# A change to a kernel

A Trainium2 kernel in Tile. Each change is traced through the code before it is run; then its result is given, and at the end why.

## The inputs

From the reference program:

~~~python
D_MODEL = 1024
BATCH = 1
SEQ = 1024
DEPTH = 2
N_MIXERS = 2
SSD_D_INNER = 2 * D_MODEL
SSD_HEAD_DIM = 64
SSD_N_HEADS = SSD_D_INNER // SSD_HEAD_DIM
SSD_N_GROUPS = 4
SSD_HEADS_PER_GROUP = SSD_N_HEADS // SSD_N_GROUPS
SSD_D_STATE = 128
SSD_D_CONV = 4
SSD_CHUNK = 128
SSD_CONV_DIM = SSD_D_INNER + 2 * SSD_N_GROUPS * SSD_D_STATE
SSD_D_IN_PROJ = SSD_D_INNER + SSD_CONV_DIM + SSD_N_HEADS
ATT_HEAD_DIM = 64
ATT_HEADS_PER_GROUP = 8
ATT_PATTERNS = ((128, 1), (512, 4), (2048, 16))
ATT_N_GROUPS = len(ATT_PATTERNS)
ATT_QKV_DIM = ATT_N_GROUPS * 3 * ATT_HEADS_PER_GROUP * ATT_HEAD_DIM
ATT_OUT_DIM = ATT_HEADS_PER_GROUP * ATT_HEAD_DIM
ROPE_THETA = 500000.0
ROPE_DIM = ATT_HEAD_DIM // 4
MOE_N_GROUPS = 4
MOE_EXPERTS_PER_GROUP = 8
MOE_N_EXPERTS = MOE_N_GROUPS * MOE_EXPERTS_PER_GROUP
MOE_TOP_K = 2
MOE_HIDDEN = 512
MOE_BLOCK = 128
DEEPNORM_ALPHA = (2 * DEPTH) ** 0.25
DEEPNORM_BETA = (8 * DEPTH) ** -0.25
LN_EPS = 1e-5
RMS_EPS = 1e-5
NEG_INF = -1e30
~~~

The reference program's inputs, by name, type and shape:

~~~text
x: float32 [1, 1024, 1024]
positions: int32 [1, 1024]
ssd_w_in: float32 [1, 1024, 5152]
ssd_conv_w: float32 [1, 4, 3072]
ssd_conv_b: float32 [1, 3072]
ssd_dt_bias: float32 [1, 32]
ssd_a_log: float32 [1, 32]
ssd_d: float32 [1, 32]
ssd_norm_w: float32 [1, 2048]
ssd_w_out: float32 [1, 2048, 1024]
attn_w_qkv: float32 [1, 1024, 4608]
attn_w_o: float32 [1, 512, 1024]
ln_g: float32 [2, 2, 1024]
ln_b: float32 [2, 2, 1024]
moe_w_router_group: float32 [2, 1024, 4]
moe_b_router_group: float32 [2, 4]
moe_w_router_expert: float32 [2, 1024, 32]
moe_b_router_expert: float32 [2, 32]
moe_w_gate: float32 [2, 32, 1024, 512]
moe_w_up: float32 [2, 32, 1024, 512]
moe_w_down: float32 [2, 32, 512, 1024]
~~~

## The kernel

This version passes the check below. Parts that the changes do not touch are left out, as marked.

~~~python
import math
from contextlib import ExitStack
import numpy as np
import concourse.bass as bass
import concourse.tile as tile
from concourse import mybir
from concourse.masks import make_identity
from concourse._compat import with_exitstack
F32 = mybir.dt.float32
F32R = mybir.dt.float32r
I32 = mybir.dt.int32
BF = mybir.dt.bfloat16
AF = mybir.ActivationFunctionType
ALU = mybir.AluOpType
AX = mybir.AxisListType
PSUM = bass.MemoryType.PSUM
DRAM = bass.MemoryType.DRAM
P = 128
D = 1024
T = 1024
NT = T // P
KD = D // P
NH = 32
INNER = 2048
CONVD = 3072
ALPHA = 4.0 ** 0.25
EPS = 1e-5
LAG = 2
ATT_LAT = 1000
SCAN_LAT = 4500
LAST_LAT = 4000
OVER = 8
C_FIN = 2
C_TAIL = 1
A_FIN = 0
A_TAIL = 1
def dap(ap, off, dims):
    return bass.AP(tensor=ap.tensor, offset=ap.offset + off, ap=[list(d) for d in dims])
def token_rows(ap, run, width, per=1, base=0):
    t0, step = run
    return dap(ap, t0 * per * width + base, [[step * per * width, P], [1, width]])
def behind(tc, *insts):
    ctx = ExitStack()
    for i in insts:
        ctx.enter_context(tc.issue_after(i.ins))
    return ctx
class Pools:
    def __init__(self, rest, **names):
        self.rest, self.names = rest, names
    def tile(self, shape, dtype, name, **kw):
        return self.names.get(name, self.rest).tile(shape, dtype, name=name, **kw)
class Threads:
    def __init__(self):
        self.now, self.live = 0.0, []
    def add(self, gen, rank):
        at = sum(it[3] <= rank for it in self.live)
        self.live.insert(at, [gen, self.now, None, rank])
    def run(self):
        while self.live:
            best = None
            for it in self.live:
# ... lines 62 to 67 left out
                if best is None or it[1] < best[1]:
                    best = it
            assert best is not None, "every thread waits"
            self.now = max(self.now, best[1])
            try:
# ... lines 73 to 81 left out
class Common:
    def __init__(self, nc, pool):
        self.ident = pool.tile([P, P], F32, name="ident")
        make_identity(nc, self.ident)
        self.ones = pool.tile([P, P], F32, name="ones")
        nc.gpsimd.memset(self.ones, 1.0)
        self.ones_b = pool.tile([P, P], BF, name="ones_b")
        nc.gpsimd.memset(self.ones_b, 1.0)
        self.striu_b = pool.tile([P, P], BF, name="striu_b")
        nc.gpsimd.affine_select(out=self.striu_b, in_=self.ones_b, compare_op=ALU.is_gt, fill=0.0, base=0,
                                pattern=[[1, P]], channel_multiplier=-1)
        self.down = pool.tile([P, 12], F32, name="down")
        nc.gpsimd.iota(self.down[:, 0:4], pattern=[[-1, 4]], base=4, channel_multiplier=0,
                       allow_small_or_imprecise_dtypes=True)
        nc.gpsimd.iota(self.down[:, 4:12], pattern=[[-1, 8]], base=8, channel_multiplier=0,
                       allow_small_or_imprecise_dtypes=True)
        self.mhalf = pool.tile([P, 1], F32, name="mhalf")
        nc.gpsimd.memset(self.mhalf, -0.5)
        self.iotap = pool.tile([P, P], F32, name="iotap")
        nc.gpsimd.iota(self.iotap, pattern=[[1, P]], base=0, channel_multiplier=0,
                       allow_small_or_imprecise_dtypes=True)
        self.iota = self.iotap[:, 0:32]
        self.triu = pool.tile([P, P], F32, name="triu")
        nc.gpsimd.affine_select(out=self.triu, in_=self.ones, compare_op=ALU.is_ge, fill=0.0, base=0,
                                pattern=[[1, P]], channel_multiplier=-1)
def split(nc, hi, lo, src):
    return nc.scalar.activation(hi, src, AF.Copy), nc.vector.tensor_sub(lo, src, hi.bitcast(F32))
def mm3(nc, out, sh, sl, mh, ml, first, last):
    nc.tensor.matmul(out, lhsT=sh, rhs=mh, start=first, stop=False)
    nc.tensor.matmul(out, lhsT=sh, rhs=ml, start=False, stop=False)
    nc.tensor.matmul(out, lhsT=sl, rhs=mh, start=False, stop=last)
def layer_norm(nc, cm, pool, dst, src, g, b, last=False):
    st = pool.tile([P, 2, 6], F32, name="ln_st", bufs=2)
    for i in range(2):
        nc.vector.bn_stats(st[:, i, :], src[:, i * 512:(i + 1) * 512])
    mv = pool.tile([P, 4], F32, name="ln_mv", bufs=2)
    nc.vector.bn_aggr(mv[:, 0:2], st.rearrange("p a b -> p (a b)"))
    nc.vector.tensor_scalar(mv[:, 2:3], mv[:, 1:2], EPS, None, op0=ALU.add)
    nc.gpsimd.tensor_tensor(mv[:, 3:4], mv[:, 2:3], cm.mhalf, op=ALU.pow)
    if last:
        nc.vector.scalar_tensor_tensor(src, src, mv[:, 0:1], g, op0=ALU.subtract, op1=ALU.mult)
        nc.vector.scalar_tensor_tensor(dst, src, mv[:, 3:4], b, op0=ALU.mult, op1=ALU.add)
        return
    nc.vector.scalar_tensor_tensor(mv[:, 2:3], mv[:, 0:1], -1.0, mv[:, 3:4], op0=ALU.mult, op1=ALU.mult)
    nc.scalar.activation(src, src, AF.Identity, scale=mv[:, 3:4], bias=mv[:, 2:3])
    nc.vector.tensor_mul(src, src, g)
    nc.gpsimd.tensor_tensor(dst, src, b, op=ALU.add)
def ssd_phase(tc, cm, x, w_in, conv_w, conv_b, dt_bias, a_log, d_skip, norm_w, w_out, ln_g, ln_b, router):
# ... lines 130 to 134 left out
    with ctx:
        cp = ctx.enter_context(tc.tile_pool(name="a_const", bufs=1, reuse_waits="tile"))
        lp = ctx.enter_context(tc.tile_pool(name="a_late", bufs=2, reuse_waits="tile"))
        ep = ctx.enter_context(tc.tile_pool(name="a_early", bufs=2, reuse_waits="tile"))
        sp = ctx.enter_context(tc.tile_pool(name="a_scan", bufs=2, reuse_waits="tile"))
        sp = Pools(sp, **{n: lp for n in "acc yh yl rs rstd ln_st ln_mv".split()},
                   **{n: ep for n in "BT CT xs zs cv_t cv_v".split()})
        wp = Pools(ep, xth=lp, xtl=lp)
        dr = ctx.enter_context(tc.tile_pool(name="a_dram", bufs=1, space=DRAM))
        ps = ctx.enter_context(tc.tile_pool(name="a_ps", bufs=1, reuse_waits="tile", space=PSUM))
        def pmm(shape, name="mm", bufs=3):
            return ps.tile(shape, F32, name=name, bufs=bufs)
        cw = cp.tile([P, P], F32, name="cw")
        rows = sp.tile([P, P], F32, name="cv_t", bufs=2)
# ... lines 149 to 154 left out
        rows2 = sp.tile([16, P], F32, name="cv_t", bufs=2)
        nc.sync.dma_start(rows2, norm_w.rearrange("(t p) -> t p", p=P))
        nwt = cp.tile([P, 16], F32, name="nwt")
# ... lines 158 to 160 left out
        dtb = cp.tile([P, NH], F32, name="dtb")
        nc.gpsimd.dma_start(dtb, dap(dt_bias, 0, [[0, P], [1, NH]]))
        av = cp.tile([P, NH], F32, name="av")
# ... lines 164 to 166 left out
        dful = cp.tile([P, 16], F32, name="dful")
        for s in range(2):
            nc.gpsimd.dma_start(dful[64 * s:64 * s + 64], dap(d_skip, s, [[0, 64], [2, 16]]))
        onesm = cp.tile([P, P], F32, name="onesm")
        nc.vector.memset(onesm, 1.0 / 512)
        lng = cp.tile([P, D], F32, name="lng")
        nc.gpsimd.dma_start(lng, dap(ln_g, 0, [[0, P], [1, D]]))
        lnb = cp.tile([P, D], F32, name="lnb")
        nc.gpsimd.dma_start(lnb, dap(ln_b, 0, [[0, P], [1, D]]))
        wdr = sp.tile([P, KD, NH], F32, name="cv_v", bufs=2)
        nc.sync.dma_start(wdr, w_in[:, 5120:5152].rearrange("(k p) n -> p k n", p=P))
        wdh = cp.tile([P, KD, NH], F32R, name="wdh")
        wdl = cp.tile([P, KD, NH], F32R, name="wdl")
        split(nc, wdh, wdl, wdr)
        carry = cp.tile([P, 24, 3], F32, name="carry")
        H = [cp.tile([P, 512], F32, name=f"H{g}") for g in range(4)]
        st = {}
        def prep(h):
            xh = wp.tile([P, KD, 512], F32R, name="xth", bufs=1)
            xl = wp.tile([P, KD, 512], F32R, name="xtl", bufs=1)
            st["x", h] = (xh, xl)
            for c in range(4):
                xt = sp.tile([P, D], F32, name="E", bufs=2)
                nc.sync.dma_start(xt, x[(4 * h + c) * P:(4 * h + c + 1) * P, :])
                for q in range(2):
                    pt = pmm([P, 4, P], "tr", 1)
# ... lines 193 to 197 left out
        def times(h):
# ... lines 199 to 203 left out
            dT = sp.tile([NH, 512], F32, name="cv_v", bufs=2)
# ... lines 205 to 209 left out
            def small(name, **kw):
                return sp.tile(N4, F32, name=name, **kw)
            w4 = sp.tile([P, 4, 4, NH], F32, name="cv_t", bufs=2)
# ... lines 213 to 244 left out
            csT = sp.tile([P, 2, P], F32, name="cv_v", bufs=2)
            nc.vector.tensor_copy(csT[:, 0], pt[:, :P])
            nc.scalar.activation(csT[:, 1], pt[:, :P], AF.Exp)
            csd = dr.tile([P, 2, P], F32, name=f"csd{h}")
            nc.sync.dma_start(csd, csT)
            st["dt", h] = (dt, cs, dec, dte, csd)
        def load(src):
            wr = wp.tile([P, src.shape[0] // P, src.shape[1]], F32, name="wr", bufs=3)
            nc.sync.dma_start(wr, src.rearrange("(k p) n -> p k n", p=P))
            return wr
        def wsplit(wr):
            wh = wp.tile(list(wr.shape), F32R, name="wh", bufs=2)
            wl = wp.tile(list(wr.shape), F32R, name="wl", bufs=2)
            split(nc, wh, wl, wr)
            return wh, wl
        def scaled(g, ns):
            wr = load(w_out[512 * g:512 * g + 512, ns])
            for k in range(4):
                nc.gpsimd.tensor_scalar(wr[:, k, :], wr[:, k, :], nwt[:, 4 * g + k:4 * g + k + 1], 1.0,
                                        op0=ALU.mult, op1=ALU.mult)
            return wr
        def ftile(h, w):
            xh, xl = st["x", h]
            wh, wl = w
            pz = pmm([P, 512])
            for k in range(KD):
                mm3(nc, pz, wh[:, k, :], wl[:, k, :], xh[:, k, :], xl[:, k, :], k == 0, k == KD - 1)
            return pz
        def conv_unit(h, f, dst, w):
            pz = ftile(h, w)
            v = sp.tile([P, 512], F32, name="cv_v", bufs=2)
# ... lines 276 to 285 left out
            t = sp.tile([P, 512], F32, name="cv_t", bufs=2)
            nc.scalar.activation(t, v, AF.Tanh)
            y = sp.tile([P, 512], F32, name=dst, bufs=8 if dst == "xs" else 2)
            nc.vector.scalar_tensor_tensor(y, t, 1.0, v, op0=ALU.add, op1=ALU.mult)
            return y
        def z_unit(h, g, f, w):
            pz = ftile(h, w)
            t = sp.tile([P, 512], F32, name="cv_t", bufs=2)
            nc.scalar.activation(t, pz, AF.Tanh, scale=0.5)
            z = sp.tile([P, 512], F32, name="zs", bufs=2)
            nc.vector.scalar_tensor_tensor(z, t, 1.0, pz, op0=ALU.add, op1=ALU.mult)
            zd = dr.tile([P, 512], F32, name=f"zd{h}_{g}_{f}")
            nc.sync.dma_start(zd, z)
            return zd
        acc = {}
        def out_unit(h, g, n, w):
            ns = slice(n * 256, (n + 1) * 256)
            wh, wl = w
            for c in range(4):
                yh, yl, rstd = st["y", h, g][c]
                if g == 0 and n == 0:
                    acc[h, c] = sp.tile([P, D], F32, name="acc", bufs=4)
# ... lines 308 to 330 left out
            def raw(i):
                if i >= len(gemms):
                    return None
                u = gemms[i]
                if u[0] == "out":
                    return scaled(u[2], slice(u[3] * 256, u[3] * 256 + 256))
                c0 = 512 * u[2] + u[3] * P if u[0] == "z" else INNER + u[3] * P
                return load(w_in[:, c0:c0 + P])
# ... lines 339 to 376 left out
        def scan(h, g, lat):
            yield lambda: ("g", h, g) in st and ("dt", h) in st
            B, C, *X = st["c", h, g]
            Z = st["z", h, g]
            dt, cs, dec, dte, csd = st["dt", h]
            gh = slice(8 * g, 8 * g + 8)
            Y = st["y", h, g]
            Bt = sp.tile([P, 4, P], F32, name="Bt", bufs=2)
# ... lines 385 to 388 left out
            S = {}
            def front(c):
                cc = slice(c * P, (c + 1) * P)
                E = sp.tile([P, 8, P], F32, name="E", bufs=2)
                o = (c * NH + 8 * g) * 2 * P
                nc.sync.dma_start(E, dap(csd, o, [[0, P], [2 * P, 8], [1, P]]))
                ecs = sp.tile([P, 4, P], F32, name="ecs", bufs=2)
# ... lines 396 to 398 left out
                zc = sp.tile([P, 4, P], F32, name="zc", bufs=2)
# ... lines 400 to 406 left out
                xr = sp.tile([P, 8, 64], F32, name="xr", bufs=2)
                nc.vector.tensor_tensor(xr, px.rearrange("p f (s q) -> p (f s) q", s=2),
                                        dt[:, c, gh, None].to_broadcast([P, 8, 64]), op=ALU.mult)
                cb = sp.tile([P, P], F32, name="cb", bufs=2)
                nc.vector.tensor_mul(cb, pcb, cm.triu)
                xrd = None
                if not (h == 1 and c == 3):
                    xrd = sp.tile([P, 8, 64], F32, name="xrd", bufs=2)
# ... lines 415 to 421 left out
            def middle(c):
# ... lines 423 to 428 left out
                if not first:
                    pyo = pmm([P, 4, P], "yo", 1)
                    for f in range(4):
                        nc.tensor.matmul(pyo[:, f, :], lhsT=H[g][:, f * P:(f + 1) * P], rhs=C[:, cc],
                                         start=True, stop=True)
                pyd = pmm([P, 4, P], "yd", 1)
                for e in range(8):
                    nc.tensor.matmul(pyd[64 * (e % 2):64 * (e % 2) + 64, e // 2, :], lhsT=xr[:, e, :],
                                     rhs=E[:, e, :], start=True, stop=True)
                if first:
                    nc.vector.tensor_copy(H[g], pst)
                elif xrd is not None:
                    H3 = H[g].rearrange("p (e q) -> p e q", e=8)
                    nc.gpsimd.tensor_tensor(H3, H3, dec[:, c, gh, None].to_broadcast([P, 8, 64]), op=ALU.mult)
                    nc.vector.tensor_tensor(H[g], H[g], pst, op=ALU.add)
                y = sp.tile([P, 4, P], F32, name="y", bufs=2)
                if not first:
                    y2 = sp.tile([P, 4, P], F32, name="y2", bufs=2)
                    nc.vector.tensor_tensor(y2, pyo, ecs, op=ALU.mult)
                for f in range(4):
                    nc.vector.scalar_tensor_tensor(y[:, f, :], X[f][:, cc], dful[:, 4 * g + f:4 * g + f + 1],
                                                   pyd[:, f, :], op0=ALU.mult, op1=ALU.add)
                if not first:
                    nc.gpsimd.tensor_tensor(y, y, y2, op=ALU.add)
                nc.vector.tensor_mul(y, y, zc)
                sq = sp.tile([P, 4, P], F32, name="sq", bufs=1)
# ... lines 455 to 457 left out
                yh = sp.tile([P, 4, P], F32R, name="yh", bufs=5)
                yl = sp.tile([P, 4, P], F32R, name="yl", bufs=5)
                split(nc, yh, yl, y)
                S[c] = yh, yl, sq
            def back(c):
                yh, yl, sq = S.pop(c)
                pr = pmm([P, 1], "sm", 1)
                nc.tensor.matmul(pr, lhsT=sq[:, 0], rhs=onesm[:, 0:1], start=True, stop=True)
                rs = sp.tile([P, 1], F32, name="rs", bufs=2)
                nc.scalar.activation(rs, pr, AF.Copy, bias=4 * EPS)
                rstd = sp.tile([P, 1], F32, name="rstd", bufs=10)
                nc.gpsimd.tensor_tensor(rstd, rs, cm.mhalf, op=ALU.pow)
                Y.append((yh, yl, rstd))
            front(0)
            yield 1000, lat
# ... lines 473 to 480 left out
        def done(h, c):
            a = acc[h, c]
            layer_norm(nc, cm, sp, a, a, lng, lnb, h == 1)
            yield 0, 7000
            yield from st["emit"](4 * h + c, a, lambda: sp.tile([P, 4, P], F32, name="yh", bufs=5),
                                  lambda: pmm([P, 4, P], "tr", 1), lambda s: pmm(s, "sm", 1), cp)
        def last_weights():
            wh = wp.tile([P, 4, D], F32R, name="xth", bufs=1)
            wl = wp.tile([P, 4, D], F32R, name="xtl", bufs=1)
            for n in range(4):
                ns = slice(n * 256, (n + 1) * 256)
                split(nc, wh[:, :, ns], wl[:, :, ns], scaled(3, ns))
            return wh, wl
        def last(c, wh, wl):
            yield lambda: len(st["y", 1, 3]) > c and "streamed" in st
            yh, yl, rstd = st["y", 1, 3][c]
            for n in range(2):
                ns = slice(n * 512, (n + 1) * 512)
                po = pmm([P, 512])
                for k in range(4):
                    mm3(nc, po, yh[:, k, :], yl[:, k, :], wh[:, k, ns], wl[:, k, ns], k == 0, k == 3)
                a = acc[1, c][:, ns]
                nc.vector.scalar_tensor_tensor(a, po, rstd, a, op0=ALU.mult, op1=ALU.add)
                yield 2600, 0
            yield from done(1, c)
        threads = Threads()
        def scans():
            for h in range(2):
                for g in range(4):
                    if (h, g) == (1, 3):
                        yield lambda: ("g", 1, 3) in st
                        w = last_weights()
                        for c in range(4):
                            threads.add(last(c, *w), A_TAIL)
                    yield from scan(h, g, SCAN_LAT if (h, g) != (1, 3) else LAST_LAT)
        threads.add(scans(), 1)
        threads.add(stream(), 2)
        threads.run()
class Router:
    def __init__(self, tc, cm, pool, keep, dram, layer, runs, w_rg, b_rg, w_re, b_re):
        nc = tc.nc
        self.tc, self.nc, self.cm, self.pool, self.runs = tc, nc, cm, pool, runs
        wr = pool.tile([P, KD, 36], F32, name=f"rw{layer}")
# ... lines 524 to 527 left out
        self.bias = pool.tile([P, 36], F32, name=f"rb{layer}")
        nc.sync.dma_start(self.bias[:, 0:4], dap(b_rg, 0, [[0, P], [1, 4]]))
        nc.sync.dma_start(self.bias[:, 4:36], dap(b_re, 0, [[0, P], [1, 32]]))
        self.lg = pool.tile([P, NT, 36], F32, name=f"lg{layer}")
        self.gates = keep.tile([P, 2, NT], F32, name=f"gates{layer}")
        self.X = dram.tile([T, D], F32, name=f"X{layer}")
        self.rid = pool.tile([P, NT, 2], F32, name=f"rid{layer}")
        for i, (t0, step) in enumerate(runs):
            nc.gpsimd.iota(self.rid[:, i, :], pattern=[[1, 2]], base=2 * t0 + 1, channel_multiplier=2 * step,
                           allow_small_or_imprecise_dtypes=True)
        self.acc = pool.tile([P, 32], F32, name=f"acc{layer}")
        self.key = pool.tile([P, 2, NT], F32, name=f"key{layer}")
        self.prefix = pool.tile([P, 9, 32], BF, name=f"prefix{layer}")
        nc.gpsimd.memset(self.prefix[:, 0, :], 0.0)
    def tile(self, i, a, half, pt, pl):
        nc = self.nc
        nc.sync.dma_start(token_rows(self.X, self.runs[i], D), a)
        hs = []
        for q in range(2):
            p = pt()
            for k in range(4):
                nc.tensor.transpose(p[:, k, :], a[:, (4 * q + k) * P:(4 * q + k + 1) * P], self.cm.ident)
            h = half()
            if q or i > 3:
                nc.scalar.activation(h, p, AF.Copy)
            else:
                nc.vector.tensor_copy(h, p)
            hs.append(h)
        yield 900, 1500
        lg = pl([P, 36])
        for k in range(KD):
            nc.tensor.matmul(lg, lhsT=hs[k // 4][:, k % 4, :], rhs=self.w[:, k, :], start=k == 0, stop=k == KD - 1)
        nc.vector.tensor_tensor(self.lg[:, i, :], lg, self.bias, op=ALU.add)
        yield 1700, 6000
    def group(self, i0, n, tmp, half, pp):
        nc, cm = self.nc, self.cm
        V = nc.vector
# ... lines 565 to 567 left out
        def t(*s):
            cnt[0] += 1
            return tmp.tile([P, 4, *s], F32, name=f"r{cnt[0]}", bufs=1)[:, :n]
        def b4(a, m):
            return a[:, :, None].to_broadcast([P, n, m])
        def first(vals, mx, down, m):
            k = t(m)
            V.tensor_tensor(k, vals, b4(mx, m), op=ALU.is_equal)
            V.tensor_tensor(k, k, down[:, None, :].to_broadcast([P, n, m]), op=ALU.mult)
            mk = t()
            V.tensor_reduce(mk, k, axis=AX.X, op=ALU.max)
            V.tensor_tensor(k, k, b4(mk, m), op=ALU.is_equal)
            return k
# ... lines 581 to 595 left out
        A = []
# ... lines 597 to 601 left out
        Ab = tmp.tile([P, 4, 32], BF, name="rAb", bufs=1)[:, :n]
        V.tensor_tensor(Ab, A[0], A[1], op=ALU.add)
# ... lines 604 to 606 left out
        pos = pp([P, n, 32])
        nc.tensor.matmul(pos, lhsT=cm.striu_b, rhs=Ab, start=True, stop=False)
        nc.tensor.matmul(pos, lhsT=cm.ones_b, rhs=self.prefix[:, i0:i0 + n, :], start=False, stop=True)
        oc, R = [], []
        for k in range(2):
# ... lines 612 to 626 left out
        if i0:
            V.tensor_tensor(self.acc, self.acc, pr, op=ALU.add)
        else:
            V.tensor_copy(self.acc, pr)
        for k in range(2):
            V.tensor_tensor(A[k], A[k], pi, op=ALU.mult)
# ... lines 633 to 658 left out
    def overflow(self, tmp, pp):
        nc, cm, V = self.nc, self.cm, self.nc.vector
        pc = pp([32, 2])
        nc.tensor.matmul(pc[:, 0:1], lhsT=self.prefix[:, 8, :], rhs=cm.ones_b[:, 0:1], start=True, stop=True)
        ex = tmp.tile([32, 1], F32, name="ov_ex", bufs=1)
        gt = tmp.tile([32, 7], F32, name="ov_gt", bufs=1)
        V.tensor_scalar(gt, cm.iota[0:32, 1:8], 128.0, None, op0=ALU.mult)
        V.tensor_tensor(gt, gt, pc[:, 0:1].to_broadcast([32, 7]), op=ALU.is_lt)
        V.tensor_reduce(ex, gt, axis=AX.X, op=ALU.add)
        pc2 = pp([32, 2])
        nc.tensor.matmul(pc2[:, 0:1], lhsT=cm.triu[0:32, 0:32], rhs=ex, start=True, stop=True)
        M = tmp.tile([32, 33], F32, name="ov_m", bufs=1)
        V.tensor_tensor(M[:, 0:16], cm.iota[0:32, 0:16], pc2[:, 0:1].to_broadcast([32, 16]), op=ALU.is_ge)
        V.tensor_tensor(M[:, 16:32], M[:, 0:16], ex.to_broadcast([32, 16]), op=ALU.mult)
        V.tensor_copy(M[:, 32:33], ex)
        pr = pp([P, 33])
        nc.tensor.matmul(pr, lhsT=cm.ones[0:32, :], rhs=M, start=True, stop=True)
        tab = self.pool.tile([P, 34], I32, name="ov_tab")
        V.tensor_scalar(tab[:, 0:16], pr[:, 0:16], 31.0, None, op0=ALU.min)
        V.tensor_copy(tab[:, 32:33], pr[:, 32:33])
        V.tensor_scalar(tab[:, 33:34], pr[:, 32:33], 1.0, 0.0, op0=ALU.subtract, op1=ALU.max)
        base = self.pool.tile([P, 16], F32, name="ov_base")
        V.scalar_tensor_tensor(base, pr[:, 16:32], -1.0, cm.iota[:, 1:17], op0=ALU.mult, op1=ALU.add)
        V.scalar_tensor_tensor(base, pr[:, 0:16], 8.0, base, op0=ALU.mult, op1=ALU.add)
        V.tensor_scalar(base, base, 128.0, None, op0=ALU.mult)
        return tab, base
    def rows(self, dst, tok, acc, tmp):
        V = self.nc.vector
        V.tensor_scalar(tmp, acc, 0.0, 2.0 * T + 1, op0=ALU.is_equal, op1=ALU.mult)
        V.scalar_tensor_tensor(dst, tmp, -1.0, acc, op0=ALU.add, op1=ALU.add)
        V.tensor_single_scalar(tok, dst, 1, op=ALU.arith_shift_right)
class Moe:
    def __init__(self, tc, cm, rt, layer, w_gate, w_up, w_down, ln_g, ln_b):
        self.tc, self.cm, self.rt, self.layer = tc, cm, rt, layer
        self.w_gate, self.w_up, self.w_down, self.ln_g, self.ln_b = w_gate, w_up, w_down, ln_g, ln_b
        self.scope = ExitStack()
    def run(self, extra=lambda tmp: None):
# ... lines 696 to 698 left out
        self.kp = kp = self.scope.enter_context(tc.tile_pool(name=f"m_keep{self.layer}", bufs=1, reuse_waits="tile",
                                                             side="right"))
        dr = self.scope.enter_context(tc.tile_pool(name=f"m_dram{self.layer}", bufs=1, space=DRAM))
        ctx = ExitStack()
        sp = ctx.enter_context(tc.tile_pool(name="m_s", bufs=2, reuse_waits="tile"))
        hp = ctx.enter_context(tc.tile_pool(name="m_h", bufs=3, reuse_waits="tile"))
        wp = ctx.enter_context(tc.tile_pool(name="m_w", bufs=6, reuse_waits="tile"))
        ps = ctx.enter_context(tc.tile_pool(name="m_ps", bufs=2, reuse_waits="tile", space=PSUM))
        self.Y = Y = dr.tile([2 * T, D], F32, name="Y")
        G = [sp.tile([P, D], F32, name=f"G{i}", bufs=1) for i in range(2)]
        self.yt = lambda: kp.tile([P, D], F32, name="yt", bufs=3)
        spare = [0]
        def raw(src, small=False, **kw):
            if small:
                n = ("yt", "lng", "yt", "lnb", "yt")[spare[0] % 5]
                wr = kp.tile([P, 1024], F32, name=n, bufs=3 if n == "yt" else 1)
                spare[0] += 1
            else:
                wr = wp.tile([P, 2048], F32, name="wr")
            if kw:
                nc.gpsimd.memset(wr, 0.0)
            self.last_load = nc.sync.dma_start(wr.rearrange("p (k n) -> p k n", n=src.shape[-1]), src, **kw)
            return wr
        def weights(src, wr, to=None):
            if isinstance(wr, tuple):
                return wr
            wh, wl = to or [hp.tile(list(wr.shape), F32R, name=n) for n in ("wh", "wl")]
            split(nc, wh, wl, wr)
            n = src.shape[-1]
            return wh.rearrange("p (k n) -> p k n", n=n), wl.rearrange("p (k n) -> p k n", n=n)
        def gather(g, tok):
            nc.gpsimd.indirect_dma_start(out=g, out_offset=None, in_=rt.X[:, :],
                                         in_offset=bass.IndirectOffsetOnAxis(ap=tok, axis=0),
                                         bounds_check=T - 1, oob_is_err=False)
        def parts(wg, wu, wd, m=4):
            up = [w.rearrange("(p k) n -> p k n", k=KD)[:, q:q + m, :] for w in (wg, wu) for q in range(0, KD, m)]
            m //= 2
            down = [wd.rearrange("(k p) n -> p k n", p=P)[:, q:q + m, :] for q in range(0, 4, m)]
            return list(zip(up, [None] * len(up))), list(zip(down, [None] * len(down)))
        def up(g, pieces, first=False):
            g = g.rearrange("t (p k) -> t k p", k=KD)
            xh = sp.tile([P, KD, P], F32R, name="xh")
            xl = sp.tile([P, KD, P], F32R, name="xl")
            for q in range(2):
                pt = ps.tile([P, 4, P], F32, name="tr")
# ... lines 744 to 746 left out
            pg = [ps.tile([P, 512], F32, name="gu") for _ in range(2)]
# ... lines 748 to 755 left out
            h = sp.tile([P, 512], F32, name="h")
# ... lines 757 to 759 left out
        def down(h, pieces, row):
            pt = ps.tile([P, 4, P], F32, name="tr")
            for k in range(4):
                nc.tensor.transpose(pt[:, k, :], h[:, k * P:(k + 1) * P], cm.ident)
            hh = sp.tile([P, 4, P], F32R, name="hh")
            hl = sp.tile([P, 4, P], F32R, name="hl")
            split(nc, hh, hl, pt)
            p = [ps.tile([P, 512], F32, name="dn") for _ in range(2)]
# ... lines 768 to 775 left out
            y = sp.tile([P, D], F32, name="y")
# ... lines 777 to 782 left out
        def load(pieces, *slots, **kw):
            for i in slots:
                pieces[i] = (pieces[i][0], raw(pieces[i][0], **kw))
        def place(v, names=("ov_row", "ov_tok")):
            key = sp.tile([P, 2 * NT], F32, name="ov_key", bufs=1)
            nc.vector.tensor_tensor(key, rt.key.rearrange("p k i -> p (k i)"), base[:, v].to_broadcast([P, 2 * NT]),
                                    op=ALU.subtract)
            pr = ps.tile([P, 1], F32, name="tr")
            for j in range(0, 2 * NT, 4):
                oc = sp.tile([P, 4, P], F32, name="h")
# ... lines 793 to 798 left out
            row, tok = [sp.tile([P, 1], I32, name=n, bufs=1) for n in names]
            rt.rows(row, tok, pr, sp.tile([P, 1], F32, name="ov_f", bufs=1))
            return row, tok
        def of_expert(e):
            return [w[bass.ds(e, 1)].rearrange("o a b -> (o a) b") for w in (w_gate, w_up, w_down)]
# ... lines 804 to 808 left out
        for i in range(2):
            U[0][i] = (U[0][i][0], weights(*U[0][i], [kp.tile([P, 2048], F32R, name=f"pre{2 * i + z}") for z in range(2)]))
        load(U[1], 0, 1)
        tab, base = rt.overflow(sp, lambda s: ps.tile(s, F32, name="tr"))
        rows = sp.tile([P, 32], I32, name="rows", bufs=1)
        toks = sp.tile([P, 32], I32, name="toks", bufs=1)
        rt.rows(rows, toks, rt.acc, sp.tile([P, 32], F32, name="rows_f", bufs=1))
# ... lines 816 to 833 left out
        for n in range(34):
# ... lines 835 to 844 left out
            with behind(tc, *[self.last_load][:n > 3]):
                if n == 6:
                    self.lng, self.lnb = [kp.tile([P, D], F32, name=n) for n in ("lng", "lnb")]
                    nc.sync.dma_start(self.lng, dap(self.ln_g, 0, [[0, P], [1, D]]))
                    nc.sync.dma_start(self.lnb, dap(self.ln_b, 0, [[0, P], [1, D]]))
                if n == 4:
                    extra(sp.tile([P, D], F32, name="y"))
                if 8 <= n < 24 and n % 2 == 0:
                    i = (n - 8) // 2
                    if i % 2 == 0:
                        t = kp.tile([P, 2, D], F32, name=f"pre{i // 2}")
# ... lines 856 to 862 left out
        ctx.close()
    def combine(self, i, store, first=False):
        nc, rt, a = self.tc.nc, self.rt, self.xa[i]
        for k in range(2):
# ... lines 867 to 877 left out
TWO_PI = 2 * math.pi
def tile_run(g, j):
    return [(j * P, 1), (512 * (j // 4) + j % 4, 4), (j, 8)][g]
class Rope:
    def __init__(self, tc, pool, tmp, positions):
        nc = tc.nc
        V = nc.vector
# ... lines 885 to 904 left out
        self.cos = pool.tile([P, 24, 8], F32, name="cosb")
        self.sin = pool.tile([P, 24, 2, 8], F32, name="sinb")
# ... lines 907 to 911 left out
        self.mask = mask = pool.tile([P, 2 * P], F32, name="mask")
# ... lines 913 to 917 left out
        self.mask2 = pool.tile([P, P], F32, name="mask2")
# ... lines 919 to 923 left out
def attn_phase(tc, cm, rope_, xd, before, w_qkv, w_o, ln_g, ln_b, runs, emit):
    nc = tc.nc
    w_qkv, w_o = w_qkv[0], w_o[0]
    V = nc.vector
    cosb, sinb, mask, mask2 = rope_.cos, rope_.sin, rope_.mask, rope_.mask2
    ctx = ExitStack()
    with ctx:
        wp = ctx.enter_context(tc.tile_pool(name="c_w", bufs=2, reuse_waits="tile"))
        xp = ctx.enter_context(tc.tile_pool(name="c_x", bufs=2, reuse_waits="tile"))
        dr = ctx.enter_context(tc.tile_pool(name="c_dram", bufs=1, space=DRAM))
        ps = ctx.enter_context(tc.tile_pool(name="c_ps", bufs=1, reuse_waits="tile", space=PSUM))
        sp = Pools(None, **{n: wp for n in "xt qk u1 u2 qt".split()}, **{n: xp for n in "xh xl kt".split()})
        late = {}
        def pmm(shape, name="mm", bufs=2):
            return ps.tile(shape, F32, name=name, bufs=bufs)
        def open_late():
            before.scope.close()
            cp = ctx.enter_context(tc.tile_pool(name="c_const", bufs=1, reuse_waits="tile", side="right"))
            sp.rest = ctx.enter_context(tc.tile_pool(name="c_late", bufs=2, reuse_waits="tile", side="right"))
            sp.names["mt"] = cp
            lng = cp.tile([P, D], F32, name="lng")
            nc.sync.dma_start(lng, dap(ln_g, 0, [[0, P], [1, D]]))
            lnb = cp.tile([P, D], F32, name="lnb")
            nc.sync.dma_start(lnb, dap(ln_b, 0, [[0, P], [1, D]]))
            late["ln"], late["tmp"] = (lng, lnb), cp
        od = dr.tile([2, T, 512], F32, name="od")
        mld = dr.tile([2, T, 16], F32, name="mld")
        def load(src):
            wr = wp.tile([P, src.shape[0] // P, src.shape[1]], F32, name="wr", bufs=2)
            nc.sync.dma_start(wr, src.rearrange("(k p) n -> p k n", p=P))
            return wr
        def weights(src):
            wr = load(src)
            wh = wp.tile(list(wr.shape), F32R, name="wh", bufs=2)
            wl = wp.tile(list(wr.shape), F32R, name="wl", bufs=2)
            split(nc, wh, wl, wr)
            return wh, wl
        KT, VT, QT, XS = {}, {}, {}, {}
        done_gemm, done_att, O0, M, A = set(), set(), {}, {}, {}
        threads = Threads()
        steps = [(g, h) for g in range(3) for h in range(2)]
        def prep(g, j, xt=None):
            if xt is None:
                xt = sp.tile([P, D], F32, name="xt", bufs=4)
                nc.sync.dma_start(xt, token_rows(xd, tile_run(g, j), D))
            xh = sp.tile([P, KD, P], F32R, name="xh", bufs=4)
            xl = sp.tile([P, KD, P], F32R, name="xl", bufs=4)
            for q in range(2):
                pt = pmm([P, 4, P], "tr", 2)
                for k in range(4):
                    nc.tensor.transpose(pt[:, k, :], xt[:, (4 * q + k) * P:(4 * q + k + 1) * P], cm.ident)
                split(nc, xh[:, 4 * q:4 * q + 4, :], xl[:, 4 * q:4 * q + 4, :], pt)
            XS[g, j] = xh, xl
        def rope(g, j, pq):
            r = sp.tile([P, 4, 64], F32, name="qk", bufs=3)
            nc.scalar.activation(r, pq.rearrange("p (a b) -> p a b", a=4), AF.Copy)
            r4 = r[:, :, 0:16].rearrange("p h (s e) -> p h s e", s=2)
            u1 = sp.tile([P, 4, 2, 8], F32, name="u1", bufs=2)
            u2 = sp.tile([P, 4, 2, 8], F32, name="u2", bufs=2)
            V.tensor_tensor(u1, r4, cosb[:, 8 * g + j, None, None, :].to_broadcast([P, 4, 2, 8]), op=ALU.mult)
            for z in range(2):
                V.tensor_tensor(u2[:, :, z, :], r4[:, :, 1 - z, :],
                                sinb[:, 8 * g + j, z, None, :].to_broadcast([P, 4, 8]), op=ALU.mult)
            V.tensor_tensor(r4, u1, u2, op=ALU.add)
            return r
        def flip(dst, n, r):
            pt = pmm([P, 2, P], "tr", 2)
            for i in range(2):
                nc.tensor.transpose(pt[:, i, :], r[:, 2 * i:2 * i + 2, :].rearrange("p a b -> p (a b)"), cm.ident)
            V.tensor_copy(dst[:, 2 * n:2 * n + 2, :], pt)
        def stream():
            pieces = [(i, s, n) for i in range(6) for s in (1, 0, 2) for n in range(2)]
            def piece(k):
                if k < len(pieces):
                    i, s, n = pieces[k]
                    c0 = (3 * steps[i][0] + s) * 512 + n * 256
                    return weights(w_qkv[:, c0:c0 + 256])
                return weights(w_o[:, (k - len(pieces)) * 512:(k - len(pieces) + 1) * 512])
# ... lines 1002 to 1005 left out
            for k, (i, s, n) in enumerate(pieces):
# ... lines 1007 to 1009 left out
                for c in range(4):
                    j = 4 * h + c
                    xh, xl = XS[g, j]
                    pq = pmm([P, 256])
                    for kk in range(KD):
                        mm3(nc, pq, xh[:, kk, :], xl[:, kk, :], wh[:, kk, :], wl[:, kk, :], kk == 0, kk == KD - 1)
                    if k == 1:
                        before.combine(4 + c, xd)
                        if c == 3:
                            open_late()
                    if s == 2:
                        if n == 0:
                            VT[g, j] = sp.tile([P, 512], F32, name="vt", bufs=8)
                        nc.scalar.activation(VT[g, j][:, n * 256:(n + 1) * 256], pq, AF.Copy)
                    else:
                        dst = KT if s == 1 else QT
                        if n == 0:
                            dst[g, j] = sp.tile([P, 4, P], F32, name="kt" if s == 1 else "qt", bufs=8 if s == 1 else 5)
# ... lines 1028 to 1037 left out
            for n in range(2):
                w = nxt
                nxt = piece(len(pieces) + 1) if n == 0 else None
                for c in range(4):
                    yield lambda c=c: c in M
                    out(c, n, *w)
                    yield 2600, 0
# ... lines 1045 to 1049 left out
        def out(i, n, wh, wl):
            ns = slice(n * 512, (n + 1) * 512)
            po = pmm([P, 512])
            m = M[i]
            for k in range(4):
                mm3(nc, po, m[:, k, :], m[:, 4 + k, :], wh[:, k, :], wl[:, k, :], k == 0, k == 3)
            if n == 0:
                A[i] = sp.tile([P, D], F32, name="xt", bufs=4)
                nc.sync.dma_start(A[i], token_rows(xd, runs[i], D))
            V.scalar_tensor_tensor(A[i][:, ns], A[i][:, ns], ALPHA, po, op0=ALU.mult, op1=ALU.add)
        def finish(i):
            layer_norm(nc, cm, sp, A[i], A[i], *late["ln"], i > 3)
            yield 0, 7000
            yield from emit(i, A[i], lambda: sp.tile([P, 4, P], F32, name="xh", bufs=4),
                            lambda: pmm([P, 4, P], "tr", 2), lambda s: pmm(s, "mm", 2), late["tmp"])
        def tail(i, wo):
            yield lambda: i in M
            for n in range(2):
                out(i, n, *wo[n])
                yield 2600, 0
            yield from finish(i)
        def attend(i):
            g, h = steps[i]
            yield lambda: i in done_gemm
            units = [(c, hq, z) for c in range(4) for hq in range(2) for z in range(2)]
            soft, pTs, tl = {}, {}, {}
            def info(c):
                j = 4 * h + c
                prev = {0: j - 1, 1: j - 4, 2: -1}[g]
                return j, ([prev] if prev >= 0 else []) + [j]
            def scores(u):
# ... lines 1081 to 1083 left out
                if c not in tl:
                    if g == 2:
                        ob = sp.tile([P, 2, 512], F32, name="ob", bufs=2)
                        t0, step = runs[j]
                        nc.sync.dma_start(ob, dap(od, t0 * 512, [[step * 512, P], [T * 512, 2], [1, 512]]))
                        mlb = sp.tile([P, 2, 16], F32, name="mlb", bufs=3)
                        nc.sync.dma_start(mlb, dap(mld, t0 * 16, [[step * 16, P], [T * 16, 2], [1, 16]]))
                        O0[j] = [ob, mlb]
                    tl[c] = (sp.tile([P, 16], F32, name="ml", bufs=6), sp.tile([P, 8], F32, name="nm", bufs=2))
# ... lines 1093 to 1096 left out
                for m in range(2):
                    for b, kb in enumerate(blocks):
                        nc.tensor.matmul(pS[:, m, b * P:(b + 1) * P], lhsT=QT[g, j][a, 2 * hq + m, :],
                                         rhs=KT[g, kb][a, 2 * hq + m, :], start=True, stop=True)
                s_ = sp.tile([P, 2, nk], F32, name="s", bufs=4)
                for m in range(2):
# ... lines 1103 to 1110 left out
            def turn(u):
# ... lines 1112 to 1118 left out
                pT = sp.tile([P, 2, nk], F32, name="pT", bufs=3)
# ... lines 1120 to 1124 left out
            def values(u):
# ... lines 1126 to 1137 left out
                if hq == 1 and z == 1:
                    o = sp.tile([P, 512], F32, name="o", bufs=2)
# ... lines 1140 to 1155 left out
        def merge(i):
            ob, mlb, o, ml = O0.pop(i)
            mx = sp.tile([P, 8], F32, name="mx", bufs=2)
            V.tensor_tensor(mx, mlb[:, 0, 0:8], mlb[:, 1, 0:8], op=ALU.max)
            V.tensor_tensor(mx, mx, ml[:, 0:8], op=ALU.max)
            e = sp.tile([P, 3, 8], F32, name="me", bufs=2)
# ... lines 1162 to 1164 left out
            w = sp.tile([P, 3, 8], F32, name="mw", bufs=2)
# ... lines 1166 to 1181 left out
            m = sp.tile([P, KD, P], F32R, name="mt", bufs=4)
# ... lines 1183 to 1185 left out
        def attention():
            for i in range(6):
                yield from attend(i)
# ... lines 1189 to 1191 left out
GROUPS = {3: (0, 4), 7: (4, 4)}
def route(rt):
    def emit(i, a, half, pt, pl, tmp):
        yield from rt.tile(i, a, half, pt, pl)
        rt.seen.add(i)
        if i in GROUPS:
            i0, n = GROUPS[i]
            yield lambda: all(k in rt.seen for k in range(i0 + n))
            yield from rt.group(*GROUPS[i], tmp, half, pl)
    return emit
@with_exitstack
def kernel_body(ctx, tc, x, positions, ssd_w_in, ssd_conv_w, ssd_conv_b, ssd_dt_bias, ssd_a_log, ssd_d,
# ... lines 1204 to 1207 left out
    cp = ctx.enter_context(tc.tile_pool(name="common", bufs=1))
    first = ExitStack()
    rp = first.enter_context(tc.tile_pool(name="router0", bufs=1))
    dr = ctx.enter_context(tc.tile_pool(name="scratch", bufs=1, space=DRAM))
    cm = Common(nc, cp)
    x2 = dr.tile([T, D], F32, name="x2")
    runs = ([tile_run(0, i) for i in range(NT)], [tile_run(2, i) for i in range(NT)])
    rt = []
    def router(layer, pool):
        rt.append(Router(tc, cm, pool, cp, dr, layer, runs[layer], moe_w_router_group[layer], moe_b_router_group[layer],
                         moe_w_router_expert[layer], moe_b_router_expert[layer]))
        return route(rt[layer])
    def moe(layer):
        return Moe(tc, cm, rt[layer], layer, moe_w_gate[layer], moe_w_up[layer], moe_w_down[layer], ln_g[layer, 1],
                   ln_b[layer, 1])
    ssd_phase(tc, cm, x, ssd_w_in, ssd_conv_w, ssd_conv_b, ssd_dt_bias, ssd_a_log, ssd_d, ssd_norm_w, ssd_w_out,
              ln_g[0, 0], ln_b[0, 0], lambda: router(0, rp))
    sp = ctx.enter_context(tc.tile_pool(name="second", bufs=1, reuse_waits="tile", side="right"))
    made = []
    m = moe(0)
    m.run(lambda tmp: made.extend([Rope(tc, sp, tmp, positions), router(1, sp)]))
    first.close()
    attn_phase(tc, cm, made[0], x2, m, attn_w_qkv, attn_w_o, ln_g[1, 0], ln_b[1, 0], runs[1], made[1])
# ... lines 1231 to 1235 left out
_INS = ['x', 'positions', 'ssd_w_in', 'ssd_conv_w', 'ssd_conv_b', 'ssd_dt_bias', 'ssd_a_log', 'ssd_d', 'ssd_norm_w',
        'ssd_w_out', 'attn_w_qkv', 'attn_w_o', 'ln_g', 'ln_b', 'moe_w_router_group', 'moe_b_router_group',
        'moe_w_router_expert', 'moe_b_router_expert', 'moe_w_gate', 'moe_w_up', 'moe_w_down']
_OUTS = [((1, 1024, 1024), 'float32')]
def kernel(**inputs):
    import concourse.bacc as _bacc
    import concourse.tile as _tile
    from concourse import mybir as _mybir
    from concourse.bass_utils import run_bass_kernel_spmd as _run
    nc = _bacc.Bacc("TRN2", target_bir_lowering=False, num_devices=1)
    arrays, args = {}, []
    for name in _INS:
        a = np.ascontiguousarray(inputs[name])
        arrays[f"in_{name}_dram"] = a
        args.append(nc.dram_tensor(f"in_{name}_dram", a.shape, _mybir.dt.from_np(a.dtype), kind="ExternalInput").ap())
    for i, (shape, dtype) in enumerate(_OUTS):
        dt = _mybir.dt.from_np(np.dtype(dtype))
        args.append(nc.dram_tensor(f"out_{i}_dram", shape, dt, kind="ExternalOutput").ap())
    with _tile.TileContext(nc, schedule_with_timeline_sim=True) as tc:
        kernel_body(tc, *args)
    r = _run(nc, [arrays], core_ids=[0])
    return r.results[0]["out_0_dram"]
~~~

## The check

Each version is built for the chip and then run in the instruction-level simulator with its race detector on. The run must end, and the outputs must be finite and agree with the reference within bounds. A version can fail by a data race, a semaphore race, a deadlock, NaN or inf, wrong values, a read of memory that it has not written, or a refusal by the build. The simulator fills memory that was never written with NaN and refuses most reads of bytes that still belong to an earlier tile. Tile gives a tile its slot at its first write; tiles of one tag take their slots in the order in which the code first writes them, while other ready work may be reordered; a deadlock over slots is found when the kernel is built.

## Change 1, to the kernel above

~~~diff
--- before.py
+++ after.py
@@ -482,7 +482,7 @@
             a = acc[h, c]
             layer_norm(nc, cm, sp, a, a, lng, lnb, h == 1)
             yield 0, 7000
-            yield from st["emit"](4 * h + c, a, lambda: sp.tile([P, 4, P], F32, name="yh", bufs=5),
+            yield from st["emit"](4 * h + c, a, lambda: sp.tile([P, 4, P], F32, name="hf", bufs=2),
                                   lambda: pmm([P, 4, P], "tr", 1), lambda s: pmm(s, "sm", 1), cp)
         def last_weights():
             wh = wp.tile([P, 4, D], F32R, name="xth", bufs=1)
@@ -525,6 +525,7 @@
         nc.sync.dma_start(wr[:, :, 4:36], w_re.rearrange("(k p) n -> p k n", p=P))
         self.w = wr
         self.seen = set()
+        self.busy = self.grouping = False
         self.bias = pool.tile([P, 36], F32, name=f"rb{layer}")
         nc.sync.dma_start(self.bias[:, 0:4], dap(b_rg, 0, [[0, P], [1, 4]]))
         nc.sync.dma_start(self.bias[:, 4:36], dap(b_re, 0, [[0, P], [1, 32]]))
@@ -541,6 +542,8 @@
         nc.gpsimd.memset(self.prefix[:, 0, :], 0.0)
     def tile(self, i, a, half, pt, pl):
         nc = self.nc
+        yield lambda: not self.busy
+        self.busy = True
         nc.sync.dma_start(token_rows(self.X, self.runs[i], D), a)
         hs = []
         for q in range(2):
@@ -558,8 +561,11 @@
         for k in range(KD):
             nc.tensor.matmul(lg, lhsT=hs[k // 4][:, k % 4, :], rhs=self.w[:, k, :], start=k == 0, stop=k == KD - 1)
         nc.vector.tensor_tensor(self.lg[:, i, :], lg, self.bias, op=ALU.add)
+        self.busy = False
         yield 1700, 6000
     def group(self, i0, n, tmp, half, pp):
+        yield lambda: not self.grouping
+        self.grouping = True
         nc, cm = self.nc, self.cm
         V = nc.vector
         gl = self.lg[:, i0:i0 + n, 0:4]
@@ -607,6 +613,8 @@
         pos = pp([P, n, 32])
         nc.tensor.matmul(pos, lhsT=cm.striu_b, rhs=Ab, start=True, stop=False)
         nc.tensor.matmul(pos, lhsT=cm.ones_b, rhs=self.prefix[:, i0:i0 + n, :], start=False, stop=True)
+        yield lambda: not self.busy
+        self.busy = True
         oc, R = [], []
         for k in range(2):
             f = t(32)
@@ -624,6 +632,7 @@
         for k in range(2):
             for i in range(n):
                 nc.tensor.matmul(pr, lhsT=oc[k][:, i, :], rhs=R[k][:, i, :], start=k + i == 0, stop=k == 1 and i == n - 1)
+        self.busy = False
         if i0:
             V.tensor_tensor(self.acc, self.acc, pr, op=ALU.add)
         else:
@@ -656,6 +665,7 @@
         V.tensor_tensor(sm, sm, gw, op=ALU.mult)
         for k in range(2):
             V.tensor_tensor(self.gates[:, k, i0:i0 + n], pw[k], sm, op=ALU.mult)
+        self.grouping = False
     def overflow(self, tmp, pp):
         nc, cm, V = self.nc, self.cm, self.nc.vector
         pc = pp([32, 2])
@@ -932,7 +942,7 @@
         xp = ctx.enter_context(tc.tile_pool(name="c_x", bufs=2, reuse_waits="tile"))
         dr = ctx.enter_context(tc.tile_pool(name="c_dram", bufs=1, space=DRAM))
         ps = ctx.enter_context(tc.tile_pool(name="c_ps", bufs=1, reuse_waits="tile", space=PSUM))
-        sp = Pools(None, **{n: wp for n in "xt qk u1 u2 qt".split()}, **{n: xp for n in "xh xl kt".split()})
+        sp = Pools(None, **{n: wp for n in "xt qk u1 u2".split()}, **{n: xp for n in "xh xl kt qt".split()})
         late = {}
         def pmm(shape, name="mm", bufs=2):
             return ps.tile(shape, F32, name=name, bufs=bufs)
@@ -1060,7 +1070,7 @@
         def finish(i):
             layer_norm(nc, cm, sp, A[i], A[i], *late["ln"], i > 3)
             yield 0, 7000
-            yield from emit(i, A[i], lambda: sp.tile([P, 4, P], F32, name="xh", bufs=4),
+            yield from emit(i, A[i], lambda: sp.tile([P, 4, P], F32, name="hf", bufs=2),
                             lambda: pmm([P, 4, P], "tr", 2), lambda s: pmm(s, "mm", 2), late["tmp"])
         def tail(i, wo):
             yield lambda: i in M
@@ -1242,7 +1252,7 @@
     import concourse.tile as _tile
     from concourse import mybir as _mybir
     from concourse.bass_utils import run_bass_kernel_spmd as _run
-    nc = _bacc.Bacc("TRN2", target_bir_lowering=False, num_devices=1)
+    nc = _bacc.Bacc("TRN2", target_bir_lowering=False, num_devices=1, dynamic_dma_scratch_size=8192)
     arrays, args = {}, []
     for name in _INS:
         a = np.ascontiguousarray(inputs[name])
~~~

### Trace

**Step 1. The hunks in order.**
- `done`: the `half` callback now gives tag `hf`, bufs=2, F32 [128,4,128] (2 KiB per partition), through `Pools` `sp` into `a_scan`; it was `yh`, bufs=5, in `a_late`.
- `Router.__init__`: two Python flags, `busy` and `grouping`, both False.
- `tile`: waits for `not self.busy`, sets it, and clears it after the `self.lg` add.
- `group`: waits for `not self.grouping` and sets it; a second wait for `busy` sits after the two `pos` matmuls; `busy` is cleared after the `pr` matmuls and `grouping` at the end.
- Attention pools: `qt` (bufs=5, 2 KiB each) moves from `c_w` to `c_x`.
- `finish`: `half` becomes `hf`, bufs=2, through `sp.rest` (`c_late`), instead of `xh` in `c_x`.
- `Bacc(...)`: `dynamic_dma_scratch_size=8192`.

**Step 2. Where does `hf` resolve, and are the operands legal?**
In the first phase `Pools.tile` does `self.names.get(name, self.rest)`; `hf` is in neither name list, so it lands in `a_scan`, which is open. In attention the rest is `None` until `open_late` sets `sp.rest`. That runs at `k == 1`, `c == 3`, while `finish` needs `A[i]`, which `out` makes only after the weight pieces. So the pool exists. Dtype and shape equal the old callback's. The copies `nc.scalar.activation(h, p, AF.Copy)` and `V.tensor_copy(h, p)` read PSUM and write SBUF, and the matmul reads SBUF; the operands are legal.

**Step 3. Are two `hf` slots enough for `tile`?**
Tile 0 writes h0 (slot 0) and h1 (slot 1), then yields `900, 1500` with `busy` True. The matmuls `lhsT=hs[k // 4]` for k=0..3 read slot 0 and for k=4..7 slot 1; then `busy` is cleared. Tile 1 then writes h0' into slot 0, whose release depends on matmuls already in the code. A middle tile, 2, and the last, 7, do the same. No second tile can ask for `hf` while the first still has reads to come, because the wait precedes its first `half()`. The matmuls that release each slot are therefore earlier in the code.

**Step 4. Can two threads pass the same flag test?**
A thread that yields a lambda is chosen in `run` and resumed. The test lines 62 to 67 are left out, but the printed loop picks one `best` per pass. The flag is set directly on resumption, before another yield. Exclusion holds if the test is made in that pass, the use other lambda waits also need.

**Step 5. Can the flags form a cycle, ending in "every thread waits"?**
Holder of `busy` in `tile`: it yields only timed pairs before `self.busy = False`. Holder of `grouping`: it may wait on `busy`. Waiter on `grouping`: it holds nothing, since `busy` was cleared in its own `tile` call. The chain is group 1 → group 0 → a tile → nothing. `group` holding `busy` spans lines 612 to 626, which are left out; no flag wait is added there by the diff. Both flags are cleared on the printed exits. The order is acyclic.

**Step 6. `oc` in two slots.**
`oc[k][:, i, :]` is a lhsT for a 128-column matmul, and the pair is live until the `pr` matmuls. If both come from `half`, they take slots 0 and 1 and are both released by `k == 1`, `i == n - 1`, just before `self.busy = False`. How `oc` and `R` are allocated is left out; should `R` also use `half`, four live tiles would not fit. Nothing printed shows that. `group` writes after `busy` is taken, so no tile's `h` sits between oc[0] and oc[1].

**Step 7. `pos` is now held across a wait.**
In the first phase `pp` is `sm` with one slot. While `group` waits, `back` may write its own `pr` in `sm`, or a tile its `lg`. Those first writes queue behind the release of `pos`, whose readers come later in the code. Is that a deadlock? The second `pos` matmul completes from `Ab` and `self.prefix`, both earlier, and the later readers that take `pos` alone can be issued ahead of the blocked writer. A cycle would need a `pos` reader to need an `hf` slot held by a tile whose `lg` waits for `pos`. Group 0 starts only after tiles 0..3 are seen, and tile 4 belongs to the second half; group 4 starts after all eight. Such an overlap is thus confined to group 0 with a tile of the second half. The exact readers are left out; with `f = t(32)` coming before any use, no printed line needs `hf` to read `pos`.

**Step 8. `a` lives longer.**
`tile` now waits before the store to `self.X` and the transposes. `acc` has four slots: acc[1,c] needs acc[0,c] released. Each serial tile yields `900, 1500` before `busy` clears, while the second half's `out` units follow its own input GEMMs of 24 matmuls per unit. In attention `xt` has four slots and A[4] follows A[0]. Suppose `out(4)` is written before tile 1: its `po` waits in `mm`, the tag `lg` uses with two slots. A[0] is released by transposes into `tr` and the store, needing no `mm`; po then drains and `lg` gets a slot. A[1] likewise needs two `tr` slots, and `h` only afterwards. A stall would need several tails written while one tile still holds `busy`, and each tail half yields 2600. This likely closes by the printed times, not by a hard dependency.

**Step 9. `qt` moved.**
`sp.tile(..., name=... "qt", bufs=... 5)` now finds `xp`. The left side loses 5 × 2 KiB in `c_w` and gains the same in `c_x`. Both pools open and close together with `ctx`; writers (`flip`) and readers (`scores`) use the handle, so no read changes owner.

**Step 10. Space and the scratch.**
Growth is 2 × 2 KiB = 4 KiB in `a_scan` and 4 KiB in `c_late`. The Trainium skill puts the Pool queue's descriptor scratch at 16 KiB per partition, taken from SBUF, so 8192 gives 8 KiB back. Growth is smaller than that; the full total cannot be formed.

Is the halved ring large enough? The skill's hang page warns of too many descriptors on the Pool queue. The printed Pool DMAs are small: `gather` moves 128 rows, and `lng` is 128 runs. The `d_skip` load has 64 × 16 = 1024 four-byte elements, about 64 descriptors of 16 B per engine if spread over 16, 1 KiB in all per ring. A partition's 8 KiB holds 512 such descriptors. The heavy loads use `nc.sync`, which does not use this ring.

**Step 11. Weighing.**
No printed access loses its order: tile dependencies still carry every read. The riskiest new access is the reuse of the two `hf` slots, closed by `yield lambda: not self.busy` before the first `half()` and by `self.busy = False` after the last reading matmul. What is left is the unseen body of `group` (a slot deadlock) and the smaller scratch. The forecast is a pass.

Verdict before the run: it passes the check (chance of passing: 79 in 100).

### Result

The version passed the check.

## Why change 1 passed

A near version deadlocked:

~~~text
DeadlockException: Deadlock detected!
Tile hf_22306 (needed by I-22307, InstActivation from kernel.py::552) is waiting for a slot of tag 'hf' (without tag= or offset=, a tile's tag is its name) of pool 'c_late' (bufs=2); all of that tag's slots are held by hf_22275, hf_22282.
Tile tr_22359 (needed by I-22360, InstMatmult from kernel.py::549) is waiting for a slot of tag 'tr' (without tag= or offset=, a tile's tag is its name) of pool 'c_ps' (bufs=2); all of that tag's slots are held by tr_22301, tr_22308.
If the tiles on a line above must be live at the same time, raise bufs= for their tag or give some of them another tag.
[cut]
~~~

From that version to this one (the hunks that bear on the fault; 2 others are left out):

~~~diff
--- before.py
+++ after.py
@@ -526,4 +526,5 @@
         self.w = wr
         self.seen = set()
+        self.busy = self.grouping = False
         self.bias = pool.tile([P, 36], F32, name=f"rb{layer}")
         nc.sync.dma_start(self.bias[:, 0:4], dap(b_rg, 0, [[0, P], [1, 4]]))
@@ -542,4 +543,6 @@
     def tile(self, i, a, half, pt, pl):
         nc = self.nc
+        yield lambda: not self.busy
+        self.busy = True
         nc.sync.dma_start(token_rows(self.X, self.runs[i], D), a)
         hs = []
@@ -559,6 +562,9 @@
             nc.tensor.matmul(lg, lhsT=hs[k // 4][:, k % 4, :], rhs=self.w[:, k, :], start=k == 0, stop=k == KD - 1)
         nc.vector.tensor_tensor(self.lg[:, i, :], lg, self.bias, op=ALU.add)
+        self.busy = False
         yield 1700, 6000
     def group(self, i0, n, tmp, half, pp):
+        yield lambda: not self.grouping
+        self.grouping = True
         nc, cm = self.nc, self.cm
         V = nc.vector
@@ -608,4 +614,6 @@
         nc.tensor.matmul(pos, lhsT=cm.striu_b, rhs=Ab, start=True, stop=False)
         nc.tensor.matmul(pos, lhsT=cm.ones_b, rhs=self.prefix[:, i0:i0 + n, :], start=False, stop=True)
+        yield lambda: not self.busy
+        self.busy = True
         oc, R = [], []
         for k in range(2):
@@ -625,4 +633,5 @@
             for i in range(n):
                 nc.tensor.matmul(pr, lhsT=oc[k][:, i, :], rhs=R[k][:, i, :], start=k + i == 0, stop=k == 1 and i == n - 1)
+        self.busy = False
         if i0:
             V.tensor_tensor(self.acc, self.acc, pr, op=ALU.add)
~~~

The riskiest place is the new tag `hf` with `bufs=2`. `Router.tile` asks for both slots (`h = half()` for q = 0 and 1), then does `yield 900, 1500` before the `lg` matmuls that read them. If another thread runs a second `tile` in that gap, it asks for a third `hf` while the matmuls that would free the first two are still to be written.

The message shows this contention: hf_22306, needed by I-22307, an activation at the copy into `h`, finds both slots of `c_late` held by hf_22275 and hf_22282. Their ids are 7 apart, as are tr_22301 and tr_22308, which fits the two halves of one tile. With both `tr` slots held as well, a further transpose, I-22360, waits for tr_22359. The rest of the cycle is cut; likely it closes through the `mm` slot that `lg` needs.

What differs is `yield lambda: not self.busy` with `self.busy = True` before the first `half()`, and `self.busy = False` after the `lg` add. `group` takes the same flag around `oc`. So each pair's readers are written before the next pair. Moving the first phase's staging from `yh` in `a_late` to `hf` in `a_scan` does not touch `c_late`. The deciding rule, from the section on the check and the message: a tile waits for a slot until a holder of that tag is released, and tiles of one tag are first written in code order.

The trace in hindsight. Step 3 decided it, with step 5 for the flags' order: the pair of `hf` slots is freed by matmuls already written. Recounted: 4 × 128 × 4 = 2048 bytes per slot, 8 × 3 = 24 matmuls per `ftile`, 64 × 16 = 1024 elements, 8192 / 16 = 512 descriptors.

Steps 6 and 7 rested on left-out lines of `group`, step 4 on left-out lines of `run`. Step 8 closed by printed yield times, and step 10 guessed how the scratch is laid out. The pass settles, for the simulator, that neither the slots nor the build's space fail. Whether the halved scratch suffices on a chip is not run.

To carry over. When a shared staging tag is cut to exactly one user's live tiles and that user yields between writing and reading them, check that a flag taken before the first write and cleared after the last reader keeps every other thread out.
